# Rework of how the second layer's mixed operands are built with queued accumulates, and retiming of the steps around it

A Trainium2 kernel in Tile, reviewed for correctness before it was run.

## The reference

~~~python
import jax, jax.numpy as jnp
from jax import lax
import numpy as np
D_MODEL = 1024
BATCH = 1
SEQ = 512
DEPTH = 2
CHUNK = 64
N_EVEN = (DEPTH + 1) // 2
N_ODD = DEPTH // 2
EPS = 1e-6
POOL_WINDOWS = (2, 4, 8, 16)
POOL_GROUP = D_MODEL // 8
POOL_WIDTH = POOL_GROUP * len(POOL_WINDOWS)
SC_WIDTH = D_MODEL // 2
SC_GROUPS = 8
CONV_WIDTH = 3
AB_IN = POOL_WIDTH + 3 * SC_WIDTH
AB_OUT = POOL_WIDTH + SC_WIDTH
GLA_HEADS = 4
GLA_DK = D_MODEL // 2
GLA_DV = D_MODEL
GLA_HK = GLA_DK // GLA_HEADS
GLA_HV = GLA_DV // GLA_HEADS
GLA_RANK = 16
GLA_TAU = 16.0
GLA_IN = 2 * GLA_DK + 2 * GLA_DV + GLA_RANK
D_FF = 2816
kernel_name = "hybrid_pool_shortconv_gla_convffn"
def rmsnorm(x, g):
    xf = x.astype(jnp.float32)
    y = xf * lax.rsqrt(jnp.mean(xf * xf, axis=-1, keepdims=True) + EPS)
    return (y * g.astype(jnp.float32)).astype(x.dtype)
def causal_dwconv(u, w, b):
    k = w.shape[0]
    s = u.shape[1]
    up = jnp.pad(u, ((0, 0), (k - 1, 0), (0, 0)))
    y = b
    for i in range(k):
        y = y + up[:, i:i + s] * w[i]
    return y
def pool_mixer(u, w, b, scale):
    bsz, s, _ = u.shape
    t = jnp.arange(1, s + 1, dtype=jnp.float32)[None, :, None]
    uf = u.astype(jnp.float32)
    outs = []
    for gi, win in enumerate(POOL_WINDOWS):
        ug = uf[..., gi * POOL_GROUP:(gi + 1) * POOL_GROUP]
        c = jnp.cumsum(ug, axis=1)
        c_lag = jnp.pad(c, ((0, 0), (win, 0), (0, 0)))[:, :s]
        mean = (c - c_lag) / jnp.minimum(t, float(win))
        outs.append(mean - ug)
    p = jnp.stack(outs, axis=2).astype(u.dtype)
    y = jnp.einsum('bsgc,gcd->bsgd', p, w).reshape(bsz, s, POOL_WIDTH) + b
    return y * scale
def gla_mixer(h, w_g2, b_g, norm_g):
    bsz, s, _ = h.shape
    f32 = jnp.float32
    q, k, v, r, gl = jnp.split(h, [GLA_DK, 2 * GLA_DK, 2 * GLA_DK + GLA_DV, 2 * GLA_DK + 2 * GLA_DV], axis=-1)
    g = jax.nn.log_sigmoid((gl @ w_g2 + b_g).astype(f32)) / GLA_TAU
    n = s // CHUNK
    def heads(t, hd):
        return t.astype(f32).reshape(bsz, n, CHUNK, GLA_HEADS, hd).transpose(0, 3, 1, 2, 4)
    q = heads(q, GLA_HK) * (GLA_HK ** -0.5)
    k = heads(k, GLA_HK)
    v = heads(v, GLA_HV)
    bcum = jnp.cumsum(heads(g, GLA_HK), axis=3)
    b_last = bcum[:, :, :, -1:]
    q_in = q * jnp.exp(bcum)
    k_in = k * jnp.exp(-bcum)
    mask = jnp.tril(jnp.ones((CHUNK, CHUNK), dtype=bool))
    att = jnp.where(mask, jnp.einsum('bhnlk,bhnmk->bhnlm', q_in, k_in), 0.0)
    o_intra = jnp.einsum('bhnlm,bhnmv->bhnlv', att, v)
    kv = jnp.einsum('bhnlk,bhnlv->bhnkv', k * jnp.exp(b_last - bcum), v)
    decay = jnp.exp(b_last[:, :, :, 0])
    def step(state, inp):
        kv_n, d_n = inp
        return d_n[..., None] * state + kv_n, state
    init = jnp.zeros((bsz, GLA_HEADS, GLA_HK, GLA_HV), f32)
    _, states = lax.scan(step, init, (jnp.moveaxis(kv, 2, 0), jnp.moveaxis(decay, 2, 0)))
    states = jnp.moveaxis(states, 0, 2)
    o = o_intra + jnp.einsum('bhnlk,bhnkv->bhnlv', q_in, states)
    o = o.transpose(0, 2, 3, 1, 4).reshape(bsz, s, GLA_HEADS, GLA_HV)
    o = o * lax.rsqrt(jnp.mean(o * o, axis=-1, keepdims=True) + EPS) * norm_g.astype(f32)
    o = o.reshape(bsz, s, GLA_DV) * jax.nn.silu(r.astype(f32))
    return o.astype(h.dtype)
def conv_ffn(h, w_up, conv_w, conv_b, w_down):
    u, v = jnp.split(h @ w_up, 2, axis=-1)
    u = causal_dwconv(u, conv_w, conv_b)
    return (jax.nn.gelu(u, approximate=False) * v) @ w_down
def setup_inputs(seed: int = 0) -> dict:
    key = jax.random.key(seed)
    ks = jax.random.split(key, 24)
    nrm = jax.random.normal
    f = jnp.float32
    return {
        "x": nrm(ks[0], (BATCH, SEQ, D_MODEL), f),
        "mix_norm": 1.0 + 0.02 * nrm(ks[1], (DEPTH, D_MODEL), f),
        "ffn_norm": 1.0 + 0.02 * nrm(ks[2], (DEPTH, D_MODEL), f),
        "ab_w_in": nrm(ks[3], (N_EVEN, D_MODEL, AB_IN), f) * D_MODEL ** -0.5,
        "pool_w": nrm(ks[4], (N_EVEN, len(POOL_WINDOWS), POOL_GROUP, POOL_GROUP), f) * POOL_GROUP ** -0.5,
        "pool_b": 0.02 * nrm(ks[5], (N_EVEN, POOL_WIDTH), f),
        "pool_scale": 1.0 + 0.02 * nrm(ks[6], (N_EVEN, POOL_WIDTH), f),
        "sc_conv_w": nrm(ks[7], (N_EVEN, CONV_WIDTH, SC_WIDTH), f) * CONV_WIDTH ** -0.5,
        "sc_conv_b": 0.02 * nrm(ks[8], (N_EVEN, SC_WIDTH), f),
        "ab_w_out": nrm(ks[9], (N_EVEN, AB_OUT, D_MODEL), f) * AB_OUT ** -0.5,
        "gla_w_in": nrm(ks[10], (N_ODD, D_MODEL, GLA_IN), f) * D_MODEL ** -0.5,
        "gla_w_g2": nrm(ks[11], (N_ODD, GLA_RANK, GLA_DK), f) * GLA_RANK ** -0.5,
        "gla_b_g": 0.1 * nrm(ks[12], (N_ODD, GLA_DK), f),
        "gla_norm": 1.0 + 0.02 * nrm(ks[13], (N_ODD, GLA_HV), f),
        "gla_w_out": nrm(ks[14], (N_ODD, GLA_DV, D_MODEL), f) * GLA_DV ** -0.5,
        "ffn_w_up": nrm(ks[15], (DEPTH, D_MODEL, 2 * D_FF), f) * D_MODEL ** -0.5,
        "ffn_conv_w": nrm(ks[16], (DEPTH, CONV_WIDTH, D_FF), f) * CONV_WIDTH ** -0.5,
        "ffn_conv_b": 0.02 * nrm(ks[17], (DEPTH, D_FF), f),
        "ffn_w_down": nrm(ks[18], (DEPTH, D_FF, D_MODEL), f) * D_FF ** -0.5,
        "final_norm": 1.0 + 0.02 * nrm(ks[19], (D_MODEL,), f),
    }
def reference(x, mix_norm, ffn_norm, ab_w_in, pool_w, pool_b, pool_scale, sc_conv_w, sc_conv_b,
              ab_w_out, gla_w_in, gla_w_g2, gla_b_g, gla_norm, gla_w_out, ffn_w_up, ffn_conv_w,
              ffn_conv_b, ffn_w_down, final_norm):
    for l in range(DEPTH):
        hn = rmsnorm(x, mix_norm[l])
        i = l // 2
        if l % 2 == 0:
            h = hn @ ab_w_in[i]
            pu, sb, sc, sx = jnp.split(h, [POOL_WIDTH, POOL_WIDTH + SC_WIDTH, POOL_WIDTH + 2 * SC_WIDTH], axis=-1)
            ya = pool_mixer(pu, pool_w[i], pool_b[i], pool_scale[i])
            yb = sb * causal_dwconv(sc * sx, sc_conv_w[i], sc_conv_b[i])
            y = jnp.concatenate([ya, yb], axis=-1) @ ab_w_out[i]
        else:
            y = gla_mixer(hn @ gla_w_in[i], gla_w_g2[i], gla_b_g[i], gla_norm[i]) @ gla_w_out[i]
        x = x + y
        x = x + conv_ffn(rmsnorm(x, ffn_norm[l]), ffn_w_up[l], ffn_conv_w[l], ffn_conv_b[l], ffn_w_down[l])
    return rmsnorm(x, final_norm)
_drawn_inputs = setup_inputs
def setup_inputs(seed=0):
    import zlib
    import numpy as np
    out = dict(_drawn_inputs(seed))
    spreads = {}
    factors = {'ffn_norm': 2.883,
     'pool_b': 3.753,
     'pool_scale': 4.369,
     'sc_conv_b': 4.108,
     'gla_b_g': 3.266,
     'gla_norm': 6.956,
     'ffn_conv_b': 4.32,
     'final_norm': 2.848}
    for name, (base, spread) in spreads.items():
        noise = np.random.default_rng([zlib.crc32(name.encode()), seed]).standard_normal(out[name].shape)
        drawn = base * np.exp(spread * noise) if base else spread * noise
        out[name] = __import__('jax').numpy.asarray(drawn.astype(out[name].dtype))
    for name, factor in factors.items():
        out[name] = (out[name] * factor).astype(out[name].dtype)
    return out
~~~

## The kernel before

This version passed the check below.

Parts that the change does not touch are left out, as marked.

~~~python
from contextlib import ExitStack
import concourse.bass as bass
import concourse.tile as tile
from concourse import mybir
from concourse._compat import with_exitstack
F32 = mybir.dt.float32
F32R = mybir.dt.float32r
I32 = mybir.dt.int32
RSQRT_BITS = float(0x5F3759DF)
AF = mybir.ActivationFunctionType
ALU = mybir.AluOpType
P = 128
T = 512
D = 1024
KD = D // P
DFF = 2816
NF = DFF // P
WINDOWS = (2, 4, 8, 16)
CHUNK = 64
NCH = T // CHUNK
NTT = T // P
HEADS = 4
EPS = 1e-6
VG = 528
RANK = 16
STACK = 96
VG_COLS = (272, 256)
VG_K = ((3, 3, 2), (4, 4))
V_WHEN = (
    (-7.5, -6.0, 0.2, -1.5, -0.6, 0.6, 1.4, 6.0, 2.6, 8.0),
    (-4.8, -3.2, 5.6, 2.0, 2.8, 3.6, 4.4, 8.4, 6.8, 10.2),
)
V_BEGIN = ((22.0, 17.0, 13.5, 9.5), (18.5, 13.5, 10.0, 4.0))
WBLK = 1024
WPITCH = WBLK + 64
SKEW = 19
VG_SKEW = 48
NBIG = 48
NSIDE = 8
AHEAD = 1
H = T // 2
HK = KD // 2
QUARTER = HK * P
TILE_ORDER = (0, 4, 1, 5, 2, 6, 3, 7)
UNIT = 1.364
MM = 0.2272
PAIR = 7 * UNIT
VUNIT = 2 * UNIT
PLAIN = 8 * UNIT
NORM = 0.46
PE_AT = {"p1": 0, "p2": 1, "p6": 3, "p5": 5, "p7": 6, "p4": 9, "p3": 11}
LEFT = {
    "p1": ("a1", 0), "p2": ("a1", 1), "p6": ("s2", 0), "p5": ("s31p", 1), "p7": ("s31p", 0), "p4": ("a2", 1),
    "p3": ("a2", 0),
}
DOWN_SEVEN = ("p1", "p2", "p6", "p5", "p7", "p3", "p4")
PE_AT_FIRST = {"p1": 0, "p2": 1, "p3": 2, "p6": 3, "p5": 4, "p7": 7, "p4": 9}
PE_AT_LAST = {"p1": 0, "p2": 1, "p6": 3, "p5": 5, "p7": 6, "p3": 7, "p4": 8}
HD = HK + 2
NPLAIN = NF - 2 * HD
DOWN_K = (5, 5)
DOWN_AT = (0, 5)
EXTRA = 2 * P
DOWN_UNIT = UNIT * HD / HK
EXTRA_AT = {"a1": (0, 0), "s31p": (0, 2), "s2": (1, 0), "a2": (1, 1)}
DOWN_LEFT = [NPLAIN + i for i in range(HK)] + [NF - 4, NF - 3]
DOWN_RIGHT = [NPLAIN + HK + i for i in range(HK)] + [NF - 2, NF - 1]
NDOWN = 4
VLOW = (1.6, 1.6)
MIX_AT = (2.0, 4.5, 7.0, 12.0)
ROWS = (1.6, 0.6, 3.6)
SILU = 5.6
ROOT = 2.2
L31 = (-1.4, -1.4)
KEYS = 1.6
GATE = 3.0
HALF_AT = ((11.0, 6.6, 5.6), (13.0, 5.2, 4.3))
LEFT_AT = 2.6
EARLY = (0, 2, 4)
SPREAD = 5
TURNED = 3
MIXT = (19.6, 25.3, 31.0, 36.7, 42.4, 48.1)
ET = (-16.0, -11.5, -9.0, -3.2, -1.7, 0.0, 0.7, 2.2, 2.25, 2.4, 4.4, 5.3, 7.6)
COLS = {}
_n = 0
for _name, _w in (
    ("mix0", 8), ("mix1", 8), ("ffn0", 8), ("ffn1", 8), ("fin", 8),
    ("pool_b", 4), ("pool_scale", 4), ("sc_w", 12), ("sc_b", 4),
    ("b_g", 4), ("gnorm", 2),
    ("fw0", 66), ("fw1", 66), ("fb0", 22), ("fb1", 22),
):
    COLS[_name] = _n
    _n += _w
NCOLS = _n
@with_exitstack
def trunk_kernel(ctx, tc, xT, cols, w_first, w_lead, w_ab, w_pool, w_abo, w_vg, w_v, w_qk, w_r, w_g2, w_go, w_up, w_dn, w_ds, w_de, out):
    nc = tc.nc
    V, S, G, PE = nc.vector, nc.scalar, nc.gpsimd, nc.tensor
    cp = ctx.enter_context(tc.tile_pool(name="cp", bufs=1))
    big = ctx.enter_context(tc.tile_pool(name="big", bufs=NBIG))
    wp = ctx.enter_context(tc.tile_pool(name="wp", bufs=3))
    wsp = ctx.enter_context(tc.tile_pool(name="wsp", bufs=4))
    hp = ctx.enter_context(tc.tile_pool(name="hp", bufs=2))
    sp = ctx.enter_context(tc.tile_pool(name="sp", bufs=2))
    ps = ctx.enter_context(tc.tile_pool(name="ps", bufs=8, space=bass.MemoryType.PSUM))
    def slot(dt=F32, name="s"):
        return big.tile([P, T], dt, tag="s", name=name)
    stage = {}
    def open_stage(name, bufs=NSIDE):
# ... lines 110 to 112 left out
        stage[name] = stage["stack"].enter_context(tc.tile_pool(name=name, bufs=bufs))
    def side(dt=F32, name="s"):
        return stage["side"].tile([P, T], dt, tag="s", name=name)
    open_stage("side")
    def half(name):
        return hp.tile([P, H], F32, tag="h", name=name)
    def bank(name="ps"):
        return ps.tile([P, T], F32, tag="ps", name=name)
    xall = cp.tile([P, KD * T], F32, tag="x", name="xall")
    x3 = xall.rearrange("p (k t) -> p k t", k=KD)
    x = [xall[:, k * T : (k + 1) * T] for k in range(KD)]
    xh = [cp.tile([P, T], F32R, tag=f"xh{k}", name=f"xh{k}") for k in range(KD)]
    xl = [cp.tile([P, T], F32R, tag=f"xl{k}", name=f"xl{k}") for k in range(KD)]
    colt = cp.tile([P, NCOLS], F32, tag="cols", name="colt")
    def col(name, i=0):
        c = COLS[name] + i
        return colt[:, c : c + 1]
    gains = cp.tile([P, KD], F32, tag="gains", name="gains")
    lead = []
    def lead_load(k0, k1):
        raw = wp.tile([P, WBLK], F32, tag="raw", name="raw_lead")[:, : (k1 - k0) * T]
# ... lines 134 to 138 left out
    first = wp.tile([P, WBLK], F32, tag="raw", name="raw_lead")[:, : T + KD]
# ... lines 140 to 154 left out
    x_load(7)
    nc.sync.dma_start(colt, cols)
    cp.tile([P, 32], F32, tag="gap", name="gap")
    ones = cp.tile([P, P], F32, tag="ones", name="ones")
    V.memset(ones, 1.0)
    ones_r = cp.tile([P, P], F32R, tag="ones_r", name="ones_r")
    V.tensor_copy(ones_r, ones)
    warm_in = sp.tile([P, 1], F32, tag="warm", name="warm_in", bufs=1)
    S.activation(warm_in, ones[:, 0:1], AF.Abs_reciprocal_sqrt)
    warm = ps.tile([P, T], F32, tag="ps", name="warm")
# ... lines 165 to 168 left out
    eps_t = cp.tile([P, 1], F32, tag="eps", name="eps_t")
    V.memset(eps_t, EPS)
    half3 = cp.tile([P, 1], F32, tag="half3", name="half3")
    V.memset(half3, 1.5)
    ident = cp.tile([P, P], F32, tag="ident", name="ident")
    G.memset(ident, 1.0)
    G.affine_select(ident, ident, [[-1, P]], ALU.is_equal, 0.0, base=0, channel_multiplier=1)
    inv = cp.tile([P, 16], F32, tag="inv", name="inv")
# ... lines 177 to 203 left out
    NBLOCKS = sum(1 for _ in weight_order())
# ... lines 205 to 208 left out
    def fetch_steps():
# ... lines 210 to 213 left out
        raw = wp.tile([P, WBLK], F32, tag="raw", name="raw")[:, :m]
        loads.append(nc.sync.dma_start(raw, src).ins)
        parts = []
        def high():
            parts.append(wsp.tile([P, WPITCH], F32R, tag="hi", name="hi")[:, h0 : h0 + m])
            S.activation(parts[0], raw, AF.Copy)
        def low():
            parts.append(wsp.tile([P, WPITCH], F32R, tag="lo", name="lo")[:, h0 : h0 + m])
            V.tensor_tensor(parts[1], raw, f32(parts[0]), ALU.subtract)
            ready.append([t.rearrange("p (k n) -> p k n", k=kt) for t in parts])
        return high, low
    def fetch():
        high, low = fetch_steps()
        high()
        low()
    def ensure(n):
# ... lines 230 to 263 left out
    def project(rhs_h, rhs_l, fl, advance=True, cut=0):
# ... lines 265 to 269 left out
        return o
    def pre_split(k, gname):
        done = S.activation(xh[k], x[k], AF.Copy, scale=col(gname, k))
        V.scalar_tensor_tensor(xl[k], x[k], col(gname, k), f32(xh[k]), ALU.mult, ALU.subtract)
        return done.ins
    def square_acc(k, acc, ts=slice(0, T), queued=False):
# ... lines 276 to 280 left out
        if queued:
            G.dma_start(acc, sq, accum_op=ALU.add)
        else:
            V.tensor_tensor(acc[:, ts], acc[:, ts], sq[:, ts], ALU.add)
    def rsqrt_small(dst, ssum, n, width, between=None):
        v = sp.tile([P, n], F32, tag=f"v{n}", name="v")
        V.tensor_scalar(v, ssum, 1.0 / width, EPS, ALU.mult, ALU.add)
        y = sp.tile([P, n], F32, tag=f"y{n}", name="y")
        S.activation(y, ssum, AF.Abs_reciprocal_sqrt, bias=eps_t, scale=1.0 / width)
        if between:
            between()
        t = sp.tile([P, n], F32, tag=f"t{n}", name="t")
# ... lines 293 to 295 left out
    def norm_wide(acc, width, name="rs"):
# ... lines 297 to 303 left out
        return rs, (
            lambda: S.activation(ah, acc, AF.Copy),
            lambda: V.tensor_tensor(al, acc, f32(ah), ALU.subtract),
            totals,
            lambda: S.activation(y, b[0], AF.Abs_reciprocal_sqrt, bias=eps_t, scale=1.0 / width),
            lambda: S.activation(t, y, AF.Square),
            lambda: V.scalar_tensor_tensor(t, b[0], width * EPS, t, ALU.add, ALU.mult),
            lambda: S.activation(t, t, AF.Identity, bias=half3, scale=-0.5 / width),
            lambda: V.tensor_tensor(rs, t, y, ALU.mult),
        )
    def spread_small(y, n):
# ... lines 315 to 319 left out
        return b
    def sums(acc, c0=0, n=NTT):
        b = bank("ss")
        for c in range(n):
            PE.matmul(b[:, c : c + 1], acc[:, (c0 + c) * P : (c0 + c + 1) * P], ones[:, 0:1], start=True, stop=True)
        return b
    def norm_rows(acc, first, second):
        y4 = sp.tile([P, NTT], F32, tag="y4", name="y4")
        rs = slot(name="rs")
        after(first, lambda: rsqrt_small(y4, sums(acc)[:, :NTT], NTT, D))
        after(second, lambda: S.activation(rs, spread_small(y4, NTT), AF.Copy))
        return y4, rs
    def conv_steps(u, wname, bname, j, nj):
        acc = []
        def tap(i):
            if i == 0:
                acc.append(slot(name="cacc"))
                S.activation(acc[0], u, AF.Identity, bias=col(bname, j), scale=col(wname, 2 * nj + j))
            else:
                a = acc[0][:, i:]
                V.scalar_tensor_tensor(a, u[:, : T - i], col(wname, (2 - i) * nj + j), a, ALU.mult, ALU.add)
            return acc[0]
        return tap
# ... lines 343 to 350 left out
    k1, k2 = range(HK), range(HK, KD)
    def mix_parts(i, gname, minus_gain):
        m = {}
        def scale():
            m["x"] = slot(name="xg")
            S.activation(m["x"], x[i], AF.Copy, scale=col(gname, i))
        def first_sum():
            if "t" in m:
                return
            xg = m["x"]
            m["t"] = slot(name="ta"), slot(name="tb")
            V.tensor_tensor(m["t"][0][:, lo_t], xg[:, lo_t], xg[:, hi_t], ALU.subtract)
        def sums():
            xg, x2 = m["x"], x[i + HK]
            first_sum()
            ta, tb = m["t"]
            gain, minus = col(gname, i + HK), minus_gain[:, i : i + 1]
            V.scalar_tensor_tensor(tb[:, lo_t], x2[:, hi_t], gain, ta[:, lo_t], ALU.mult, ALU.add)
            V.scalar_tensor_tensor(tb[:, hi_t], x2[:, lo_t], minus, tb[:, lo_t], ALU.mult, ALU.add)
            V.scalar_tensor_tensor(ta[:, hi_t], x2[:, hi_t], gain, xg[:, hi_t], ALU.mult, ALU.subtract)
        def high():
            m["h"] = {}
            for n in (1, 0):
                m["h"][n] = slot(F32R, "th")
                S.activation(m["h"][n], m["t"][n], AF.Copy)
        def low():
            parts = {}
            for n in (1, 0):
                lo = slot(F32R, "tl")
                V.tensor_tensor(lo, m["t"][n], f32(m["h"][n]), ALU.subtract)
                parts[n] = m["h"][n], lo
            return parts
        return scale, first_sum, sums, high, low
    def mix_by_dma(i, gname, minus_gain):
        m = {}
        def start():
            ta, tb = m["t"] = slot(name="ta"), slot(name="tb")
            gain, minus = col(gname, i + HK), minus_gain[:, i + HK : i + HK + 1]
            V.tensor_scalar(ta[:, lo_t], x[i][:, lo_t], col(gname, i), None, ALU.mult)
            V.tensor_scalar(ta[:, hi_t], x[i][:, hi_t], minus_gain[:, i : i + 1], None, ALU.mult)
            S.activation(tb[:, lo_t], x[i + HK][:, hi_t], AF.Copy, scale=gain)
            S.activation(tb[:, hi_t], x[i + HK][:, lo_t], AF.Copy, scale=minus)
            for out, part in (
                (ta[:, lo_t], ta[:, hi_t]), (ta[:, hi_t], tb[:, lo_t]), (tb[:, lo_t], ta[:, lo_t]), (tb[:, hi_t], tb[:, lo_t]),
            ):
                G.dma_start(out, part, accum_op=ALU.add)
        def high(n):
            m["h", n] = slot(F32R, "th")
            S.activation(m["h", n], m["t"][n], AF.Copy)
        def low(n):
            lo = slot(F32R, "tl")
            V.tensor_tensor(lo, m["t"][n], f32(m["h", n]), ALU.subtract)
            return m["h", n], lo
        return start, high, low
    def operands(mixed):
        def of_x(ks, ts):
            return [xh[k][:, ts] for k in ks], [xl[k][:, ts] for k in ks]
        def of_mix(n, ts):
            return [mixed[i][n][0][:, ts] for i in k1], [mixed[i][n][1][:, ts] for i in k1]
        return {
            "p1": lambda: of_x(k1, lo_t), "p2": lambda: of_x(k2, lo_t), "p3": lambda: of_x(k2, hi_t),
            "p5": lambda: of_mix(0, lo_t), "p7": lambda: of_mix(0, hi_t),
            "p6": lambda: of_mix(1, lo_t), "p4": lambda: of_mix(1, hi_t),
        }
    events = []
    def at(t, fn):
        events.append((t, len(events), fn))
    planned = (mybir.EngineType.PE, mybir.EngineType.DVE, mybir.EngineType.Activation)
    tail = {}
    def run_plan():
        steps = sorted(events, key=lambda e: e[:2])
        events.clear()
        with tc.manual_schedule(engines=set(planned)):
            for n, (_, _, fn) in enumerate(steps):
                with ExitStack() as order:
# ... lines 426 to 437 left out
    def seven_weights(src, base, pool, sums, behind=False, lead=None, later=0.0, begin=(26.0, 20.0, 15.4, 9.7), early=0.0, low31=None, when=None, shared=None):
        w = {}
        def load_sum():
            s31 = w["s31"] = stage[pool].tile([P, WBLK], F32, tag="sum", name="s31", bufs=sums)
            part = src[:, None, D : D + QUARTER].broadcast_to([P, 2, QUARTER])
            nc.sync.dma_start(s31.rearrange("p (a n) -> p a n", a=2), part)
        def add_sum():
            part = src.rearrange("p (a n) -> p a n", a=4)[:, 0:4:3, :]
            G.dma_start(w["s31"].rearrange("p (a n) -> p a n", a=2), part, accum_op=ALU.add)
        def load_left():
            w["raw", 0] = wp.tile([P, WBLK], F32, tag="raw", name="raw")
            nc.sync.dma_start(w["raw", 0], src[:, :D])
        def load_right():
            w["raw", 1] = wp.tile([P, WBLK], F32, tag="raw", name="raw")
            nc.sync.dma_start(w["raw", 1][:, QUARTER:], src[:, D + QUARTER :])
        def tiles(kind, wide):
            if wide:
                return wsp.tile([P, WPITCH], F32R, tag=kind, name=kind)[:, SKEW : SKEW + WBLK]
            if shared:
                return shared(kind)
            tag, bufs = "s" + kind[0], 2 if pool == "up" else 1
            return stage[pool].tile([P, T + 64], F32R, tag=tag, name=tag, bufs=bufs)[:, SKEW : SKEW + T]
        def high(name, src, wide=True):
            h = tiles("hi", wide)
            S.activation(h, src(), AF.Copy)
# ... lines 463 to 481 left out
        steps = (
            (lambda: high("a1", lambda: w["raw", 0])), (lambda: low("a1")), (lambda: high("s31p", lambda: w["s31"])),
            s2_sum, (lambda: high("s2", lambda: w["raw", 1][:, :QUARTER], False)), (lambda: low("s2", False)),
            s4_sum, (lambda: high("a2", lambda: w["raw", 1])), (lambda: low("s31p")), (lambda: low("a2")),
        )
        given, when = when, (-6.75, -4.35, -2.7, -2.4, -1.65, -0.95, -0.3, 1.55, 1.5, 3.3)
# ... lines 488 to 504 left out
    def extra_weights(src, base, queued):
        e = {}
        blocks = src.rearrange("p (a n) -> p a n", a=4)
        def load():
            raw = e["raw"] = wp.tile([P, WBLK], F32, tag="raw", name="raw_e")
# ... lines 510 to 515 left out
        def queued_sum():
            if queued:
                G.dma_start(e["s31"], blocks[:, 0:4:3, :], accum_op=ALU.add)
        def first_sums():
            if not queued:
# ... lines 521 to 523 left out
        def load_right():
            e["xe"] = stage["dn"].tile([P, 3 * EXTRA], F32, tag="xe", name="xe", bufs=1)
            nc.sync.dma_start(e["xe"][:, 2 * EXTRA :], src[:, 3 * EXTRA :])
        def sums():
            r, t = e["raw"], e["xe"]
            V.scalar_tensor_tensor(t[:, :EXTRA], r[:, 3 * EXTRA :], -1.0, r[:, :EXTRA], ALU.mult, ALU.subtract)
            V.tensor_tensor(t[:, EXTRA : 2 * EXTRA], r[:, EXTRA : 2 * EXTRA], t[:, :EXTRA], ALU.subtract)
        def part(kind, i, lo, hi):
            if (kind, i) not in e:
                e[kind, i] = wsp.tile([P, WPITCH], F32R, tag=kind, name=f"{kind}_e")[:, SKEW : SKEW + WBLK]
            return e[kind, i][:, lo:hi], e["xe" if i else "raw"][:, lo:hi]
        def high(*args):
            h, raw = part("hi", *args)
            S.activation(h, raw, AF.Copy)
        def low(*args):
            h = part("hi", *args)[0]
            low, raw = part("lo", *args)
            V.tensor_tensor(low, raw, f32(h), ALU.subtract)
        whole, sums_31, left, right = (0, 0, 2 * EXTRA), (0, 2 * EXTRA, WBLK), (1, 0, EXTRA), (1, EXTRA, 3 * EXTRA)
        for t, step in zip(ET if queued else (-10.6, *ET[1:]), (
            load, queued_sum, load_right, lambda: high(*whole), lambda: low(*whole), first_sums, sums,
            lambda: high(*left), lambda: low(*left), lambda: high(*sums_31), lambda: low(*sums_31),
            lambda: high(*right), lambda: low(*right),
        )):
            at(base + t, step)
        return e
    def seven_product(w, b, ops, name, out, first, ts, only=None, low_last=False, extra=None):
        if out not in b:
            b[out] = bank("st" + out)
        piece, side = LEFT[name]
        ks = [slice(side * QUARTER + k * P, side * QUARTER + (k + 1) * P) for k in range(HK)]
        h, lo = [[t[:, c] for c in ks] for t in w[piece]]
        if extra:
            i, c = EXTRA_AT[piece]
            ks = [slice((c + side) * EXTRA + k * P, (c + side) * EXTRA + (k + 1) * P) for k in range(HD - HK)]
            h, lo = [x0 + [extra[e, i][:, c] for c in ks] for x0, e in ((h, "hi"), (lo, "lo"))]
        ah, al = ops[name]()
        for i in range(3) if only is None else (only,):
            wt, a = ((h, ah), (lo, ah), (h, al))[i] if low_last else ((h, ah), (h, al), (lo, ah))[i]
            for k in range(len(a)):
                PE.matmul(
                    b[out][:, ts], wt[k], a[k],
                    start=first and i == 0 and k == 0, stop=i == 2 and k == len(a) - 1,
                    skip_group_check=True,
                )
    def negated(gname, t, n=HK):
        minus = sp.tile([P, n], F32, tag=f"mg{n}", name="minus_gain", bufs=1)
        at(t, lambda: V.tensor_scalar(minus, colt[:, COLS[gname] + KD - n : COLS[gname] + KD], -1.0, None, ALU.mult))
        return minus
    def mix_out(name, gname, acc, lead, fetched):
        mixed = [None] * HK
        tile = 3 * KD * MM
        t = start = -KD * tile
        minus = negated(gname, start)
        o, ends = {}, {}
        def part(n, ks, first, last):
            if first:
                o[n] = (bank(name), *ready.pop(0))
            out, h, lo = o[n]
            accumulate(out, h[:, ks, :], lo[:, ks, :], y_h[ks], y_l[ks], first, last, loose=True)
        for ks, first in ((slice(0, 6), True), (slice(6, KD), False)):
            for n in range(lead):
                at(t, lambda n=n, ks=ks, first=first: part(n, ks, first, not first))
                t += 3 * (ks.stop - ks.start) * MM
                ends[n] = t
        for n in range(lead, KD):
            at(t, lambda n=n: part(n, slice(0, KD), True, True))
            t += tile
            ends[n] = t
        for n in range(fetched, KD):
            t = start + n * tile
            block(t - 13.0, t - 10.0, t - 8.5)
        parts = [mix_parts(i, gname, minus) for i in range(HK)]
        sq = {}
        def outputs(n, j, e):
            def low():
                V.scalar_tensor_tensor(xl[j], x[j], col(gname, j), f32(xh[j]), ALU.mult, ALU.subtract)
            def square():
                sq[n] = acc if n == 0 else slot(name="sq")
                S.activation(sq[n], x[j], AF.Square)
                if 0 < n < KD - 1 and n != 2:
                    G.dma_start(acc if n % 2 else sq[2], sq[n], accum_op=ALU.add)
            def add_square():
                V.tensor_tensor(acc, acc, sq[2], ALU.add)
                V.tensor_tensor(acc, acc, sq[n], ALU.add)
            at(e + 0.1, lambda: V.tensor_tensor(x[j], o[n][0], x[j], ALU.add))
            at(e + 0.9, lambda: S.activation(xh[j], x[j], AF.Copy, scale=col(gname, j)))
            if j < HK:
                at(e + 1.6, parts[j][0])
# ... lines 613 to 615 left out
            else:
                _, _, sums, high, split_low = parts[j - HK]
                def done():
                    mixed[j - HK] = split_low()
                at(e + 1.0, sums)
                at(e + 1.9, low)
                at(e + 2.0, high)
                at(e + 3.2, done)
                at(e + 3.3, square)
# ... lines 625 to 629 left out
    def ffn(l, acc, mixed, finish, ahead, halves_last=False):
# ... lines 631 to 645 left out
        def seven(j, base):
# ... lines 647 to 668 left out
            ):
# ... lines 670 to 674 left out
                for i in range(3) if j == 0 and name in ("p2", "p3") else (None,):
                    wait = 1.5 * UNIT if (name, i) == ("p2", 2) else (i or 0) * UNIT / 3
                    at(t + wait, lambda a=(name, out, first, ts, i, j == 0 and name in ("p2", "p3")): product(*a))
            late = UNIT + NORM if j == 0 else 0.0
            at(base + 1.45, keep_p1)
# ... lines 680 to 682 left out
            after = base + PAIR + (NORM + 1.6 if j == 0 else NORM + 0.5 if j == 1 else 0.0)
            at(after + 4.1, lambda: S.activation(q["u"][:, lo_t], b["x"][:, :H], AF.Copy, scale=-1.0))
            at(after + 4.5, u_scaled)
            conv_at(j, after, q)
# ... lines 687 to 692 left out
        def split_m():
            j = len(mh)
            pool = stage["dn"] if j < NDOWN // 2 else big
            mh.append(pool.tile([P, T], F32R, tag="s", name="mh"))
            ml.append(pool.tile([P, T], F32R, tag="s", name="ml"))
            split(mh[j], ml[j], ms[j])
        mixed_m = {}
        def mix_m(i, t):
# ... lines 701 to 706 left out
            def right_part():
# ... lines 708 to 710 left out
                mixed_m["p3", i] = h[:, hi_t], lo[:, hi_t]
            def sums():
                m1, m2 = ms[DOWN_LEFT[i]], ms[DOWN_RIGHT[i]]
                V.tensor_tensor(m1[:, lo_t], m1[:, lo_t], m1[:, hi_t], ALU.subtract)
# ... lines 715 to 728 left out
            at(t + 0.4, right_part)
            at(t + 1.1, sums)
            at(t + 3.4, ta_part)
            at(t + 4.0, tb_part)
        for t, part in zip((5.9, 6.3, 7.99 * UNIT, 11.5, 12.0, 12.7, 13.4, 14.1), norm):
            at(t, part)
        def gelu_table():
            ready_in = sp.tile([P, 1], F32, tag="warm", name="warm", bufs=1)
# ... lines 737 to 798 left out
        def add_x(j, out, ts=slice(0, T), queued=False):
            V.tensor_tensor(out, out, rs[:, ts], ALU.mult)
            if queued:
                G.dma_start(x[j], out, accum_op=ALU.add)
            else:
                V.tensor_tensor(x[j][:, ts], out, x[j][:, ts], ALU.add)
# ... lines 805 to 811 left out
        def last_pair(p, base):
# ... lines 813 to 826 left out
            def kept_block(n):
                parts, side = [], P * (DOWN_K[0] - 2)
                def load():
                    src, kt, wide, _ = next(order)
                    fetched[0] += 1
                    parts.append(wp.tile([P, WBLK], F32, tag="raw", name="raw")[:, : kt * wide])
                    loads.append(nc.sync.dma_start(parts[0], src).ins)
                def high():
                    if not rest:
                        rest.append(slot(F32R, "rest"))
                    parts.append(stage["dn"].tile([P, WBLK], F32R, tag="sum", name="kept", bufs=2))
                    S.activation(parts[1][:, : 5 * P], parts[0], AF.Copy)
                def low():
# ... lines 840 to 844 left out
                    late[DOWN_AT[n]] = blocks[0][:, :5, :], [blocks[0][:, 5 + k, :] if k < 3 else blocks[1][:, k - 3, :] for k in range(5)]
                return load, high, low
            def left_half(ts):
                kk = q["kk"][:, ts]
# ... lines 849 to 939 left out
    def lead_split(n):
        raw, k0, k1 = lead[n]
        hi = wsp.tile([P, WPITCH], F32R, tag="hi", name="hi_lead")[:, : (k1 - k0) * T]
        lo = wsp.tile([P, WPITCH], F32R, tag="lo", name="lo_lead")[:, : (k1 - k0) * T]
# ... lines 944 to 1017 left out
    def pool_back(g, ph, pl):
# ... lines 1019 to 1022 left out
        ya = slot(name="ya")
        V.tensor_scalar(ya, o, col("pool_b", g), col("pool_scale", g), ALU.add, ALU.mult)
        split(y_h[g], y_l[g], ya)
    pw_raw = wp.tile([P, WBLK], F32, tag="raw", name="raw_pw")[:, : 4 * P]
# ... lines 1027 to 1048 left out
    def down_out(j):
        if not total:
            total.append(slot(name="acc"))
        if j >= KD - 2:
            pre_split(j, "mix1")
        square_acc(j, total[0])
    ffn(0, acc, mixed, down_out, 2)
# ... lines 1056 to 1069 left out
    def v_tile(c):
        return slot(F32R, "vt") if c == NTT - 1 else stage["gla"].tile([P, T], F32R, tag="v", name="vt", bufs=NSIDE - 2)
    vtok = [[v_tile(c) for _ in range(2)] for c in range(NTT)]
    vlow = [[None] * 2 for c in range(NTT)]
    gl = [sp.tile([P, STACK], F32, tag="gl", name="gl", bufs=4) for _ in range(NTT)]
# ... lines 1075 to 1082 left out
    y4 = sp.tile([P, NTT], F32, tag="y4", name="y4")
    y4n = sp.tile([P, NTT], F32, tag="y4", name="y4n")
# ... lines 1085 to 1101 left out
    def gate_logits(h):
        zb = bank("z")
        PE.matmul(zb, g2[:, h * P : (h + 1) * P], glT, start=True, stop=True)
        heads[h]["z"] = slot(name="z")
        S.activation(heads[h]["z"], zb, AF.Identity, bias=col("b_g", h))
    def gate_sizes(h):
        e = heads[h]["e"] = slot(name="e")
        S.activation(e, heads[h]["z"], AF.Abs)
    def log_gate(h):
        e = heads[h]["e"]
        S.activation(e, e, AF.Exp, scale=-1.0)
    def log_gate2(h):
        e = heads[h]["e"]
# ... lines 1115 to 1130 left out
    def decays2(h):
        enb = heads[h]["enb"] = slot(name="enb")
        S.activation(enb, heads[h]["bc"], AF.Exp, scale=-1.0 / 16.0)
    def decays3(h):
        bc, ek = heads[h].pop("bc"), heads[h]["ek"]
        S.activation(bc, bc, AF.Exp, scale=1.0 / 16.0)
        S.activation(ek, ek, AF.Exp, scale=1.0 / 16.0)
        heads[h]["eb"] = bc
    v_banks = {}
# ... lines 1140 to 1151 left out
    def v_out(b, n, c):
        o = v_banks[b][c]
        v = vcols(c, b * 256, 256)
        S.activation(v, o[:, :256], AF.Copy, scale=y4n[:, c : c + 1])
        if n > 256:
            V.tensor_scalar(
# ... lines 1158 to 1179 left out
    def keys2(h):
# ... lines 1181 to 1185 left out
        dec = q["dec"] = sp.tile([P, NTT], F32, tag="dec", name="dec", bufs=4)
        V.tensor_tensor(dec[:, :, None], last_decay(q, 0), last_decay(q, 1), ALU.mult)
    def scores(h):
# ... lines 1189 to 1193 left out
        for p in range(NTT):
            both = slice(p * P, (p + 1) * P)
            od = slice(p * P + CHUNK, (p + 1) * P)
            PE.matmul(ab[:, od], q["ka"][:, both], q["q"][:, od], start=True, stop=True)
        tb = q["tb"] = bank("kot")
        for p in range(NTT - 1):
            cs = slice(p * P, (p + 1) * P)
            PE.transpose(tb[:, cs], q["kb"][:, cs], ident)
    def masked(h):
        ab, att = heads[h].pop("ab"), att_t[h % 2]
# ... lines 1204 to 1208 left out
    def masked_low(h):
        high, low = heads[h]["att"]
        V.tensor_tensor(low, att_t[h % 2], f32(high), ALU.subtract)
    def key_rows(h):
        q = heads[h]
        q["kt"] = slot(F32R, "kt"), slot(F32R, "ktl")
        S.activation(q["kt"][0][:, : T - P], q["tb"][:, : T - P], AF.Copy)
    def key_lows(h):
        high, low = [t[:, : T - P] for t in heads[h]["kt"]]
        V.tensor_tensor(low, heads[h].pop("tb")[:, : T - P], f32(high), ALU.subtract)
    def three(out, w, cs, c, h, first):
        wh, wl = w
# ... lines 1221 to 1246 left out
    def out_norm(h, t, root=2.2):
        q = heads[h]
        small = {}
        def squares():
            two = [slot(name="ot") for _ in range(2)]
            q["ot"] = [two[p // 2][:, p % 2 * 256 : p % 2 * 256 + 256] for p in range(NTT)]
            small["s"] = sp.tile([P, NTT], F32, tag="os", name="os")
            for p in range(NTT):
                S.activation(
                    q["ot"][p], q["o"][p], AF.Square, scale=y4[:, p : p + 1], accum_out=small["s"][:, p : p + 1]
                )
        def mean():
            small["v"] = sp.tile([P, NTT], F32, tag="v4", name="v")
            V.tensor_scalar(small["v"], small["s"], 1.0 / 256, EPS, ALU.mult, ALU.add)
        def factor():
            r = sp.tile([P, NTT], F32, tag="t4", name="t")
            y = sp.tile([P, NTT], F32, tag="oy", name="oy")
            f = q["f"] = sp.tile([P, NTT], F32, tag="of", name="of")
# ... lines 1265 to 1269 left out
            V.tensor_tensor(f, y, y4, ALU.mult)
        def scale():
            for p in range(NTT):
                S.activation(q["ot"][p], q["o"][p], AF.Copy, scale=q["f"][:, p : p + 1])
        at(t, squares)
        at(t + root, mean)
        at(t + root + 0.2, factor)
        at(t + root + 2.2, scale)
    def rows(h):
        q = heads[h]
        q["yt"] = [bank("yt") for _ in range(2)]
        for e in range(2):
            for p in range(NTT):
                PE.transpose(q["yt"][e][:, p * P : (p + 1) * P], q["ot"][p][:, e * P : (e + 1) * P], ident)
    def out_gate(h, e, t, split):
        i = 2 * h + e
        def gate():
            V.scalar_tensor_tensor(sil[i], heads[h]["yt"][e], col("gnorm", e), sil[i], ALU.mult, ALU.mult)
        def high():
            y_h[i] = slot(F32R, "yh")
            S.activation(y_h[i], sil[i], AF.Copy)
        def low():
            y_l[i] = slot(F32R, "yl")
            V.tensor_tensor(y_l[i], sil[i], f32(y_h[i]), ALU.subtract)
        at(t, gate)
        at(t + 0.8, high)
        at(t + split, low)
    def mix_in_plan(i, t):
        start, high, low = mix_by_dma(i, "mix1", minus_gain)
        mixed[i] = {}
        def done(n):
            mixed[i][n] = low(n)
        at(t, start)
        for n, wait in ((1, 14.5), (0, 13.0)):
            at(t + wait, lambda n=n: high(n))
            at(t + wait + 0.8, lambda n=n: done(n))
    t = 0.0
    def then(us, fn):
        nonlocal t
        at(t, fn)
        t += us
    def next_block(lead=13.0, high=8.0, low=6.6):
        block(t - lead, t - high, t - low)
    at(12.5, lambda: V.tensor_copy(mask, maskf))
    at(13.0, g2_split)
    minus_gain = negated("mix1", 0.0, KD)
    mixed = [None] * HK
    for i in range(HK):
        mix_in_plan(i, MIX_AT[i])
    first = True
    for b, (n, ks) in enumerate(zip(VG_COLS, VG_K)):
        k0 = 0
        for i, kt in enumerate(ks):
            if b or i > 1:
                next_block()
            then(kt * 12 * n * 0.000443, lambda b=b, n=n, k0=k0, kt=kt: v_chunk(b, n, k0, kt))
            k0 += kt
            if b == 0 and i == 1:
                then(0.9, lambda: rsqrt_small(y4, sums(acc)[:, :NTT], NTT, D))
                at(t + 2.0, lambda: V.scalar_tensor_tensor(y4n, y4, -1.0, y4, ALU.mult, ALU.mult))
            if b == 0 and i == 2:
                then(0.9, lambda: S.activation(rs, spread_small(y4, NTT), AF.Copy))
            if b == 1 and i == 0:
                then(0.5, low_rank)
            if (b, i) == (1, 1):
                for h in range(HEADS):
                    then(0.24, lambda h=h: gate_logits(h))
# ... lines 1337 to 1405 left out
    def v_pair():
# ... lines 1407 to 1409 left out
        def shared(kind):
            if kind not in both:
                both[kind] = [wsp.tile([P, WPITCH], F32R, tag=kind, name=kind), 0]
# ... lines 1413 to 1442 left out
        def keep(tile, sign):
            q[tile] = slot(name="vs")
            S.activation(q[tile], b["x"], AF.Copy, scale=sign)
        def add(tile, out, op=ALU.add):
            V.tensor_tensor(q[tile], q[tile], b[out], op)
        def scaled(tile, c):
            v = vcols(2 * tile[1] + c, 512 + 256 * tile[0], 256)
            S.activation(v, q[tile][:, c * 256 : c * 256 + 256], AF.Copy, scale=y4n[:, 2 * tile[1] + c : 2 * tile[1] + c + 1])
        def lows(tile, c):
            cc = 2 * tile[1] + c
# ... lines 1453 to 1533 left out
    ready_in = sp.tile([P, 1], F32, tag="warm", name="warm", bufs=1)
# ... lines 1535 to 1550 left out
    def root(b):
        y2 = sp.tile([P, 2], F32, tag="y2", name="y2")
        y = sp.tile([P, 2], F32, tag="v2", name="y")
        t = sp.tile([P, 2], F32, tag="t2", name="t")
        S.activation(y, b[:, :2], AF.Abs_reciprocal_sqrt, bias=eps_t, scale=1.0 / D)
        V.scalar_tensor_tensor(t, b[:, :2], D * EPS, y, ALU.add, ALU.mult)
        V.scalar_tensor_tensor(t, t, -0.5 / D, y, ALU.mult, ALU.mult)
# ... lines 1558 to 1565 left out
    def gained(j, ts):
        S.activation(x[j][:, ts], x[j][:, ts], AF.Copy, scale=col("fin", j))
    def scale_first(ks):
        b = scaled["tokens"]
# ... lines 1570 to 1573 left out
    def last_half():
        j = KD - 1
        sq = square(j, hi_t)
        xf = slot(name="xf")[:, : T // 2]
        V.tensor_scalar(xf, x[j][:, hi_t], col("fin", j), None, ALU.mult)
        scale_first(tuple(k for k in range(0, KD, 2) if k not in EARLY))
        to = [[bank("to") for e in range(2)] for c in range(2)]
# ... lines 1581 to 1585 left out
        for k in range(TURNED):
            turn(k)
        sums = totals((squares[0][:, hi_t], half_squares[KD - 2][:, hi_t], sq))
        for k in range(TURNED, KD):
            turn(k)
        y2 = root(sums)
        for c in range(2):
            res = [slot(name="res") for e in range(2)]
            S.activation(res[0], to[c][0], AF.Copy, scale=y2[:, c : c + 1])
            V.tensor_scalar(res[1], to[c][1], y2[:, c : c + 1], None, ALU.mult)
            for e in range(2):
                queue = nc.scalar if c and not e else nc.sync
                queue.dma_start(second_out[c * P : (c + 1) * P, e * T : (e + 1) * T], res[e])
    def last(what, arg=None):
# ... lines 1600 to 1602 left out
        if what == "table":
            table = sp.tile([P, 1], F32, tag="warm", name="warm", bufs=1)
# ... lines 1605 to 1610 left out
        elif what == "right":
            square(KD - 1, lo_t)
            gained(KD - 1, lo_t)
        elif what == "sums":
            scaled["y2"] = root(totals((acc[:, lo_t], half_squares[KD - 1][:, lo_t])))
        elif what == "spread":
            scaled["tokens"] = spread_small(scaled["y2"], 2)
        elif what == "scale":
            scale_first(arg)
        elif what == "end":
# ... lines 1621 to 1625 left out
_OUTS = [((2, D, T // 2), "float32")]
# ... lines 1627 to 1630 left out
def kernel(**inputs):
# ... lines 1632 to 1687 left out
    for name, v in host.items():
        v = np.ascontiguousarray(v)
        arrays[f"in_{name}"] = v
        args.append(nc.dram_tensor(f"in_{name}", v.shape, mybir.dt.from_np(v.dtype), kind="ExternalInput").ap())
    for i, (shape, dtype) in enumerate(_OUTS):
        dt = mybir.dt.from_np(np.dtype(dtype))
        args.append(nc.dram_tensor(f"out_{i}", shape, dt, kind="ExternalOutput").ap())
# ... lines 1695 to 1700 left out
~~~

## The change

The second layer's mixer needs, per pair of model tiles, two 512-column operands that are signed sums of the two sequence halves. The new version forms the first operand with two vector instructions from a gain-scaled copy and leaves only two accumulating DMAs to finish the second, where four were chained before. The first operand can therefore be split much sooner, so the split steps and `MIX_AT` are respaced and the value-weight steps in `V_WHEN` are shifted to fit. The negated gains shrink back to the four columns that are still used, under one tag.

~~~diff
--- before.py
+++ after.py
@@ -26,10 +26,10 @@
 STACK = 96
 VG_COLS = (272, 256)
 VG_K = ((3, 3, 2), (4, 4))
 V_WHEN = (
-    (-7.5, -6.0, 0.2, -1.5, -0.6, 0.6, 1.4, 6.0, 2.6, 8.0),
-    (-4.8, -3.2, 5.6, 2.0, 2.8, 3.6, 4.4, 8.4, 6.8, 10.2),
+    (-7.5, -6.0, 1.0, -0.6, 0.2, 1.0, 1.8, 6.0, 3.2, 8.4),
+    (-4.8, -3.2, 5.6, 2.4, 3.1, 3.8, 4.6, 8.8, 6.8, 10.4),
 )
 V_BEGIN = ((22.0, 17.0, 13.5, 9.5), (18.5, 13.5, 10.0, 4.0))
 WBLK = 1024
 WPITCH = WBLK + 64
@@ -66,9 +66,9 @@
 DOWN_LEFT = [NPLAIN + i for i in range(HK)] + [NF - 4, NF - 3]
 DOWN_RIGHT = [NPLAIN + HK + i for i in range(HK)] + [NF - 2, NF - 1]
 NDOWN = 4
 VLOW = (1.6, 1.6)
-MIX_AT = (2.0, 4.5, 7.0, 12.0)
+MIX_AT = (4.0, 8.0, 12.0, 16.0)
 ROWS = (1.6, 0.6, 3.6)
 SILU = 5.6
 ROOT = 2.2
 L31 = (-1.4, -1.4)
@@ -382,27 +382,30 @@
             return parts
         return scale, first_sum, sums, high, low
     def mix_by_dma(i, gname, minus_gain):
         m = {}
+        def scale():
+            m["x"] = slot(name="xg")
+            S.activation(m["x"], x[i], AF.Copy, scale=col(gname, i))
         def start():
-            ta, tb = m["t"] = slot(name="ta"), slot(name="tb")
-            gain, minus = col(gname, i + HK), minus_gain[:, i + HK : i + HK + 1]
-            V.tensor_scalar(ta[:, lo_t], x[i][:, lo_t], col(gname, i), None, ALU.mult)
-            V.tensor_scalar(ta[:, hi_t], x[i][:, hi_t], minus_gain[:, i : i + 1], None, ALU.mult)
-            S.activation(tb[:, lo_t], x[i + HK][:, hi_t], AF.Copy, scale=gain)
-            S.activation(tb[:, hi_t], x[i + HK][:, lo_t], AF.Copy, scale=minus)
-            for out, part in (
-                (ta[:, lo_t], ta[:, hi_t]), (ta[:, hi_t], tb[:, lo_t]), (tb[:, lo_t], ta[:, lo_t]), (tb[:, hi_t], tb[:, lo_t]),
-            ):
-                G.dma_start(out, part, accum_op=ALU.add)
+            tb = slot(name="tb")
+            m["t"] = [slot(name="ta"), tb]
+            S.activation(tb[:, lo_t], x[i + HK][:, hi_t], AF.Copy, scale=col(gname, i + HK))
+            S.activation(tb[:, hi_t], x[i + HK][:, lo_t], AF.Copy, scale=minus_gain[:, i : i + 1])
+        def sums():
+            xg, (ta, tb) = m["x"], m["t"]
+            V.tensor_tensor(ta[:, lo_t], xg[:, lo_t], xg[:, hi_t], ALU.subtract)
+            V.scalar_tensor_tensor(ta[:, hi_t], x[i + HK][:, hi_t], col(gname, i + HK), xg[:, hi_t], ALU.mult, ALU.subtract)
+            G.dma_start(tb[:, lo_t], ta[:, lo_t], accum_op=ALU.add)
+            G.dma_start(tb[:, hi_t], tb[:, lo_t], accum_op=ALU.add)
         def high(n):
             m["h", n] = slot(F32R, "th")
             S.activation(m["h", n], m["t"][n], AF.Copy)
         def low(n):
             lo = slot(F32R, "tl")
             V.tensor_tensor(lo, m["t"][n], f32(m["h", n]), ALU.subtract)
             return m["h", n], lo
-        return start, high, low
+        return scale, start, sums, high, low
     def operands(mixed):
         def of_x(ks, ts):
             return [xh[k][:, ts] for k in ks], [xl[k][:, ts] for k in ks]
         def of_mix(n, ts):
@@ -565,11 +568,11 @@
                     b[out][:, ts], wt[k], a[k],
                     start=first and i == 0 and k == 0, stop=i == 2 and k == len(a) - 1,
                     skip_group_check=True,
                 )
-    def negated(gname, t, n=HK):
-        minus = sp.tile([P, n], F32, tag=f"mg{n}", name="minus_gain", bufs=1)
-        at(t, lambda: V.tensor_scalar(minus, colt[:, COLS[gname] + KD - n : COLS[gname] + KD], -1.0, None, ALU.mult))
+    def negated(gname, t):
+        minus = sp.tile([P, HK], F32, tag="mg", name="minus_gain", bufs=1)
+        at(t, lambda: V.tensor_scalar(minus, colt[:, COLS[gname] + HK : COLS[gname] + KD], -1.0, None, ALU.mult))
         return minus
     def mix_out(name, gname, acc, lead, fetched):
         mixed = [None] * HK
         tile = 3 * KD * MM
@@ -1294,14 +1297,16 @@
         at(t, gate)
         at(t + 0.8, high)
         at(t + split, low)
     def mix_in_plan(i, t):
-        start, high, low = mix_by_dma(i, "mix1", minus_gain)
+        scale, start, sums, high, low = mix_by_dma(i, "mix1", minus_gain)
         mixed[i] = {}
         def done(n):
             mixed[i][n] = low(n)
-        at(t, start)
-        for n, wait in ((1, 14.5), (0, 13.0)):
+        at(t, scale)
+        at(t + 0.7, start)
+        at(t + 0.8, sums)
+        for n, wait in ((0, 2.6), (1, 8.0)):
             at(t + wait, lambda n=n: high(n))
             at(t + wait + 0.8, lambda n=n: done(n))
     t = 0.0
     def then(us, fn):
@@ -1311,9 +1316,9 @@
     def next_block(lead=13.0, high=8.0, low=6.6):
         block(t - lead, t - high, t - low)
     at(12.5, lambda: V.tensor_copy(mask, maskf))
     at(13.0, g2_split)
-    minus_gain = negated("mix1", 0.0, KD)
+    minus_gain = negated("mix1", 0.0)
     mixed = [None] * HK
     for i in range(HK):
         mix_in_plan(i, MIX_AT[i])
     first = True
~~~

## The check

The check is the build for the chip, then a run in the instruction-level simulator with its race detector on. The run must end, and the outputs must be finite and agree with the reference within bounds. The ways it can end:

A. it passes
B. a data race: two accesses to the same memory (SBUF, PSUM or DRAM) that nothing orders, a PSUM bank conflict among them
C. a semaphore race: a wait that different increments can meet, or an increment or clear that is not ordered with a wait and can change what the wait sees
D. deadlock or hang: instructions wait on each other for ever, whether the build finds the cycle, the simulator stops, or the run times out
E. NaN or inf turns up in an output or on the way
F. wrong values: finite, but they differ from the reference by more than the check allows
G. a read of memory that was never written or still holds another tile's data, or an access out of bounds
H. the build refuses the kernel: no space, an operand or instruction that the hardware rules do not allow, or a check of the builder such as low-precision accumulation
I. the chip stops the program with an error

## The review, before the run

**Algebra of the operands (highest value risk).** Write a = g1·x1 and b = g2·x2.
- The old chain gave `ta` = [a_lo − a_hi, b_hi − a_hi]. It gave `tb` = [b_hi + ta_lo, −b_lo + tb_lo].
- The new `sums` writes `ta_lo` as `xg_lo − xg_hi`. It writes `ta_hi` as `x2_hi*gain − xg_hi`, because `ALU.mult, ALU.subtract` gives (in0·s) − in1.
- `start` seeds `tb` with b_hi and −b_lo, and the two DMAs add `ta_lo` and then the finished `tb_lo`. All four halves match the old ones, and they match `mix_parts`.

**Index of the negated gain.** `negated` now holds columns HK..KD, so `minus_gain[:, i : i + 1]` is the negated gain of tile i+HK. That is what `x[i + HK][:, lo_t]` needs. The old `i + HK` index into eight columns went away together with the eight-column tile. `mix_out` gets the same slice as before, since KD − n = HK for n = 4.

**Order of the two accumulates.** The second DMA reads what the first writes, and the Trainium skill's "DMA: Bandwidth & Descriptors" says that a shared queue does not order this. Both are ordinary traced accesses of `tb`, so a wait on the first DMA's completion is generated, as it was for the four-DMA chain. `high(1)` reads all of `tb` and waits for both. `high(0)` reads `ta`, whose only writers are the two vector instructions. The `ta` slot is released only after the DMA that reads it.

**Event order in Python.** `scale` at t sets `m["x"]`, `start` at t+0.7 sets `m["t"]`, and `sums` runs at t+0.8. `high`/`low` run at 2.6/3.4 for n=0 and at 8.0/8.8 for n=1. The last operand is now ready at 16 + 8.8 = 24.8, against 12 + 15.3 = 27.3 before, so no product can look it up too early. The local names `sums` and `scale` do not leak into the outer scope, so `sums(acc)` in the plan still finds the outer function.

**The `mg` tag, one slot for three tiles.** The order is `mix_out` of layer 0, then mix1, then `mix_out` of layer 1. A cycle would need a later tile's first write to be planned ahead of an earlier tile's last read. The mix1 tile is written at 0.0 and last read at 16.7. The `mix_out` times start near −43.6 on a separate time base and consume the mixer's results, so they must belong to other plans. The split into plans is in omitted lines, so this is inferred.

**Slots of `big` (48).** `xg` adds one slot per tile, from t to t+0.8. The eventual hold is 16 slots (four per tile), as before, reached about 2.5 us sooner. At t=18 the count is about 13 against 11, and at t=21 about 15 against 13. `gate_logits` starts claiming `z` slots only near 24.8, so the later peak does not grow.

**`V_WHEN`.** Sorted, both lists keep their step order. If the two blocks share a base, the only interleaving that flips is `s31p` low of block 0 against `s2` high of block 1, which are on DVE and ACT. The allocation order of `hi`, `lo` and the shared tile is unchanged. The gap between block 0's `s4_sum` and block 1's `s2_sum` stays 0.6, which matters because four raw tiles share three `raw` slots. The new tie at 1.0 is between ACT and DVE. `s2` low at 3.8 still precedes 3·UNIT = 4.09.

**GpSimd queue.** The mix accumulates are issued by 16.8 and depend only on earlier ACT and DVE work and, for the second of each pair, on the first. A late DMA stalls `high(1)` on ACT but cannot close a cycle.

**Smaller checks.** All new operands are fp32 in SBUF at partition 0, with no PSUM. Both halves of `ta` and `tb` are written before any whole-tile read. `xg` is written whole before use.

**Least trusted place:** the slot order, both the `mg` reuse across plans and the retimed steps against the three `raw` slots, because `v_pair` and parts of `run_plan` are not shown.

A 90%, B 2%, C 0.5%, D 4%, E 0.5%, F 1.5%, G 0.5%, H 1%, I 0%.

Forecast: A

## The result

The version passed the check. It also gave the right result on a Trainium2 chip.

## An earlier try

An earlier version of this change deadlocked:

~~~text
DeadlockException: Deadlock detected!
Tile s31_5870 (needed by I-5871, InstDMACopy from kernel.py::446) is waiting for a slot of tag 'sum' of pool 'gla' (bufs=2); all of that tag's slots are held by s31_5457, s31_5513.
Tile raw_5755 (needed by I-5756, InstDMACopy from kernel.py::455) is waiting for a slot of tag 'raw' (without tag= or offset=, a tile's tag is its name) of pool 'wp' (bufs=3); all of that tag's slots are held by raw_5574, raw_5668, raw_5676.
If the tiles on a line above must be live at the same time, raise bufs= for their tag or give some of them another tag.
  line 1700, in kernel: with tile.TileContext(nc) as tc:
~~~

From that version to this one:

~~~diff
--- before.py
+++ after.py
@@ -21,20 +21,20 @@
 NTT = T // P
 HEADS = 4
 EPS = 1e-6
 VG = 528
 RANK = 16
 STACK = 96
 VG_COLS = (272, 256)
 VG_K = ((3, 3, 2), (4, 4))
 V_WHEN = (
-    (-7.5, -6.0, 1.6, -0.4, 0.6, 1.6, 3.6, 6.0, 3.0, 8.4),
-    (-4.8, -3.2, 5.6, 1.0, 2.0, 2.6, 4.6, 8.8, 6.8, 10.4),
+    (-7.5, -6.0, 1.0, -0.6, 0.2, 1.0, 1.8, 6.0, 3.2, 8.4),
+    (-4.8, -3.2, 5.6, 2.4, 3.1, 3.8, 4.6, 8.8, 6.8, 10.4),
 )
 V_BEGIN = ((22.0, 17.0, 13.5, 9.5), (18.5, 13.5, 10.0, 4.0))
 WBLK = 1024
 WPITCH = WBLK + 64
 SKEW = 19
 VG_SKEW = 48
 NBIG = 48
 NSIDE = 8
 AHEAD = 1
@@ -1299,19 +1299,19 @@
         at(t + split, low)
     def mix_in_plan(i, t):
         scale, start, sums, high, low = mix_by_dma(i, "mix1", minus_gain)
         mixed[i] = {}
         def done(n):
             mixed[i][n] = low(n)
         at(t, scale)
         at(t + 0.7, start)
         at(t + 0.8, sums)
-        for n, wait in ((0, 2.6), (1, 10.0)):
+        for n, wait in ((0, 2.6), (1, 8.0)):
             at(t + wait, lambda n=n: high(n))
             at(t + wait + 0.8, lambda n=n: done(n))
     t = 0.0
     def then(us, fn):
         nonlocal t
         at(t, fn)
         t += us
     def next_block(lead=13.0, high=8.0, low=6.6):
         block(t - lead, t - high, t - low)
~~~

## Which parts matter

Each of these was run through the same check:

- the change without its part at lines 386 to 404 (from `def start():`) of the kernel before: was refused by the build ("ValueError: not enough values to unpack (expected 5, got 3) /   line 1698, in kernel: trunk_kernel(tc, *args) /   line 1320, in trunk_kernel: mix_in_plan(i, MIX_AT[i])")
- the change without its part at lines 569 to 571 (from `def negated(gname, t, n=HK):`) of the kernel before: passed the check

## Why

**The operand chain keeps its numbers.** With a = g1·x1 and b = g2·x2, `start` seeds `tb` with b_hi and −b_lo. The two vector steps of `sums` write a_lo − a_hi and b_hi − a_hi into `ta`. The queued adds then give `tb_lo` = b_hi + a_lo − a_hi and `tb_hi` = −b_lo + `tb_lo`. These are the four halves the old chain of four DMAs produced. Swapping the two queued lines would have made `tb_hi` equal b_hi − b_lo, finite and wrong (not run).

**The accumulates are ordered by tracked accesses.** `G.dma_start(tb[:, hi_t], tb[:, lo_t], accum_op=ALU.add)` reads what the line before it writes. A shared queue does not order the two. Both are traced accesses of `tb`, so the second waits for the first's completion. `high(1)` reads all of `tb` and waits for both. The race detector found nothing.

**The index and the narrowed gain tile match.** `negated` now holds columns HK..KD, and `start` reads `minus_gain[:, i : i + 1]`. Keeping the old `i + HK` index would have named columns 4 to 7 of a four-column tile (not run).

**The single gain slot.** The run that kept the old `negated` definition also passed. The new call passes no third argument, so that run had n = HK and one slot under `mg4`. It covers the same four columns and the same sharing with `mix_out`. It shows that the rewritten definition is neutral, and both passes show that the sharing causes no deadlock.

**The value-weight steps: what the earlier try points to.** The `V_WHEN` times are the likely narrow place.
- If both blocks share a base, block 0's `s4_sum` was at 1.4 and block 1's `s2_sum` at 2.0 in the kernel before. They are at 1.8 and 2.4 now. In the try that deadlocked they were at 3.6 and 1.0, so the order was reversed.
- Counted from `def seven_weights`, line 455 is the DMA in `load_right` and line 446 the one in `load_sum`.
- The tile numbers rise from the holders s31_5457, s31_5513, raw_5574, raw_5668 and raw_5676 to the waiters raw_5755 and s31_5870. If the numbers follow code order, every holder comes before its waiter, and each waiter needs an earlier tile to be released.
- The two blocks load four `raw` tiles, and `wp` has `bufs=3`. The fourth load needs one of the first three back.
- The reading that fits is this. A reversed order puts a vector step that needs block 1's right tile ahead of the vector step that releases an earlier `raw` tile. The planned engine order then closes the cycle.
- The passing version keeps the release first.

**What the evidence does not settle.** The bodies of `s2_sum`, `s4_sum` and `v_pair` are left out, so the base of each block and the last reader of each `raw` tile are inferred. The try also had a wait of 10.0 in place of 8.0 for n = 1, and no run separates the two differences. The message names only `sum` and `raw`, not the `s` tag that the mix tiles use, which points to `V_WHEN` without proving it. Whether the `sum` wait is a cause or follows from the `raw` wait is also open. The run without the new `mix_by_dma` body failed only on unpacking (`expected 5, got 3`). It says nothing about data or slots.

## On a chip

The version gave the right result on a Trainium2 chip, so the values are confirmed there as well. The Trainium skill's "DMA: Bandwidth & Descriptors" warns that a DMA which reads bytes an earlier DMA writes can see stale data even on the same queue, so the two queued adds on `tb` rest on the completion wait between them. Nothing shown says whether the new step times made the kernel faster.

## The review in hindsight

The forecast was right. The deciding steps were the half-by-half algebra of `ta` and `tb`, and the sorting of both `V_WHEN` rows. The review wrote that the gap between block 0's `s4_sum` and block 1's `s2_sum` "stays 0.6, which matters because four raw tiles share three raw slots". That is the order the deadlocked try had reversed, by 2.6, and the `raw` tag is one of the two tags its message names. The review also named the retimed steps against the three `raw` slots as part of its least trusted place and gave a deadlock 4%.

One gap is real. The review did not count the `sum` tag, although `load_sum` claims a tile from it and the retimed `s31p` steps read that tile. The try's message shows both slots of that tag held in pool `gla`. The new times keep the step order within each row, and the version passed, so the gap did no harm here.

That the gain tiles are written in separate plans was marked as inferred, because the split into plans is in left-out lines. The passes bear out the conclusion that the shared slot is safe.

## What to carry to other kernels

When steps on engines with a planned order are retimed, sort all the new times together and compare each cross-block order with the old one. Count the tiles of every tag against its `bufs`: where there is one tile more than slots, the step that releases a slot must, on an engine with a planned order, stay ahead of any step on the same engine that needs the next tile. When DMAs that accumulate into one tile are chained, check that each has a tracked dependency on the one before, because a shared queue does not order them.
